# A change to a kernel

A Trainium2 kernel in raw Bass for eight cores. Each change is traced through the code before it is run; then its result is given, and at the end why.

## The inputs

From the reference program:

~~~python
D_MODEL = 1024
BATCH = 1
SEQ = 1024
DEPTH = 1
CHUNK = 64
MEM_LEN = 256
Q_BLOCK = 128
FOX_HEADS = 8
FOX_HEAD_DIM = 64
FOX_WIDTH = FOX_HEADS * FOX_HEAD_DIM
FORGET_BIAS = 2.0
SSM_GROUP = 16
SSM_WIDTH = 512
SSM_GROUPS = SSM_WIDTH // SSM_GROUP
SSM_STATE = 64
DT_MIN = 1e-3
DT_MAX = 1e-1
CA_HEADS = 8
CA_HEAD_DIM = 64
CA_WIDTH = CA_HEADS * CA_HEAD_DIM
CA_LEFT_CHUNKS = 8
CA_BAND = (CA_LEFT_CHUNKS + 1) * CHUNK
REL_MIN = -(CHUNK - 1)
REL_MAX = 4 * CHUNK
N_REL = REL_MAX - REL_MIN + 1
N_BRANCH = 3
XA_HEADS = 4
XA_HEAD_DIM = D_MODEL // XA_HEADS
D_FF = 2816
CONV_WIDTH = 3
DN_ALPHA = (2 * DEPTH) ** 0.25
DN_BETA = (8 * DEPTH) ** -0.25
LN_EPS = 1e-5
NEG_INF = -1e30
_SPLITS = (FOX_WIDTH, FOX_WIDTH, FOX_WIDTH, FOX_HEADS, SSM_WIDTH,
           CA_WIDTH, CA_WIDTH, CA_WIDTH, D_MODEL, D_MODEL, D_MODEL)
N_IN = sum(_SPLITS)
kernel_name = "hybrid_fox_s5_chunkattn_deepnorm"
~~~

The reference program's inputs, by name, type and shape, before any split over the cores:

~~~text
x: float32 [1, 1024, 1024]
mem: float32 [1, 256, 1024]
w_in: float32 [1, 1024, 6664]
b_in: float32 [1, 6664]
ssm_lambda_re: float32 [1, 32, 64]
ssm_lambda_im: float32 [1, 32, 64]
ssm_log_dt: float32 [1, 32]
ssm_b_re: float32 [1, 32, 64, 16]
ssm_b_im: float32 [1, 32, 64, 16]
ssm_c_re: float32 [1, 32, 16, 64]
ssm_c_im: float32 [1, 32, 16, 64]
ssm_d: float32 [1, 512]
ca_rel_bias: float32 [1, 8, 320]
w_fox_o: float32 [1, 512, 1024]
w_ssm_glu: float32 [1, 512, 2048]
w_ca_o: float32 [1, 512, 1024]
w_o: float32 [1, 1024, 1024]
xa_wq: float32 [1, 1024, 1024]
xa_wkv: float32 [1, 1024, 2048]
xa_wo: float32 [1, 1024, 1024]
ffn_w_up: float32 [1, 1024, 5632]
ffn_conv_w: float32 [1, 3, 2816]
ffn_conv_b: float32 [1, 2816]
ffn_w_down: float32 [1, 2816, 1024]
ln_g: float32 [1, 3, 1024]
ln_b: float32 [1, 3, 1024]
~~~

## The kernel

This version passes the check below. Parts that the changes do not touch are left out, as marked.

~~~python
from contextlib import ExitStack
import concourse.bass as bass
from concourse import mybir
F32 = mybir.dt.float32
F32R = mybir.dt.float32r
BF16 = mybir.dt.bfloat16
ALU = mybir.AluOpType
ACT = mybir.ActivationFunctionType
AXX = mybir.AxisListType.X
CORES = 8
P = 128
D = 1024
S = 1024
KD = D // P
HALF = 512
HD = 64
HEADS = 8
PAIRS = HEADS // 2
QN = S // CORES
HALO = 2
OWN = QN + HALO
NX = S + HALO
PRIOR = NX - OWN
NPB = PRIOR // P
K0 = HALO
CA0 = NX - OWN - 8 * 64 - 64 + HALO
CAK = NX - CA0
CAQ = 640
CAH = 576
MEM = 256
XH_HEADS = 4
# ... lines 32 to 37 left out
LOWEST = -3.0e38
# ... lines 39 to 43 left out
ST = 16
# ... lines 45 to 47 left out
STAGES = (("su", 2), ("fk", 2), ("fv", 2), ("ck", 2), ("cv", 2), ("fq", 2), ("cq", 2), ("gs", 4),
# ... lines 49 to 58 left out
PAIR_LIST = []
for _name, _count in STAGES[5:]:
    if _name in ("glu", "foxo", "cao"):
        PAIR_LIST += [(_name, j, [2 * SLOT0[_name] + j]) for j in range(2 * _count)]
    elif _name == "down":
# ... lines 64 to 67 left out
PAIR0 = {}
for _m, (_name, _j, _) in enumerate(PAIR_LIST):
    PAIR0.setdefault(_name, _m)
PAIR_PIECE = {m: pcs for m, (_, _, pcs) in enumerate(PAIR_LIST)}
STAGE_PAIRS = {n: [m for m, (s, _, _) in enumerate(PAIR_LIST) if s == n] for n, _ in STAGES[5:]}
# ... lines 73 to 83 stand in the diff
    return place, gate
HOME, HOME_GATE = homes()
def pair_bank(m):
# ... lines 87 to 92 stand in the diff
PAIR_BANK = [pair_bank(m) for m in range(len(PAIR_LIST))]
PAIR_BEFORE = [max((k for k in range(m) if PAIR_BANK[k] == PAIR_BANK[m]), default=None)
               for m in range(len(PAIR_LIST))]
ACT_EMPTIES = ("fq", "cq", "gs", "gate", "km", "vm", "vl", "xq")
# ... lines 97 to 103 stand in the diff
BLOCKS += [(1, "u", 1, b) for b in range(NPB)]
OUTER = 6
OWN0, U1 = NPB, NPB + 4
SU_BLOCKS = len(BLOCKS)
# ... lines 108 to 116 left out
for _j, (_s, _, _, _) in enumerate(BLOCKS):
    FIRST.setdefault(_s, _j)
N_BLOCKS = len(BLOCKS)
SPLIT_AFTER = {FIRST.get(_s + 1, N_BLOCKS) - 1: _s for _s in range(1, NA)}
SPLIT_AFTER[U1 + 2] = 0
def block_bank(j):
    return j if j < OUTER else (j - OUTER) % 4
# ... lines 124 to 130 stand in the diff
G_AFTER = {}
for _t, _b in enumerate([1, 1, 2, 2, 3, 3] + [4, 4, 5, 6, 7, 8, 9, 10, 10, 11]):
    G_AFTER.setdefault(FIRST[SLOT0["fk"] + 1] + _b, []).append(_t)
assert FIRST[SLOT0["fv"]] == FIRST[SLOT0["fk"] + 1] + 4
# ... lines 135 to 150 stand in the diff
def unit_width(u):
    kind, h = UNITS[u]
    return S if kind == "fox" else CAH if h < 0 else CAQ
def turns(u):
    kind, h = UNITS[u]
    if kind == "fox":
        cols = [(P * b, b) for b in range(8)]
    elif h < 0:
        cols = [(0, 0)] + [(64 + P * b, b + 1) for b in range(4)]
    else:
        cols = [(P * b, b) for b in range(5)]
    return [cols[:4], cols[4:]]
def hybrid_layer(nc, xT, x_own, memT, w_slots, w_ff, b_ff, b_cols, su_bias, valid_u, valid_k, fox_halo_mask,
                 ca_mask, ca_halo_mask, halo_on, g_row, b_row, back_count, lam_re, lam_im, log_dt, b_re, b_im, c_re, c_im,
                 ssm_d, rel, rel_halo, conv, ln_cols, cum_scratch, out):
    with ExitStack() as ctx:
        sem = lambda name: ctx.enter_context(nc.semaphore(name))
        base, KB = 16512, 1024
        def at(name, kb, cols, dt=F32):
            return nc.alloc_sbuf_tensor_at(name, [P, cols], dt, offset=base + int(kb * KB))
        XH, XL = at("XH", 0, KD * NX, F32R), at("XL", 32.25, KD * NX, F32R)
        WH, WL = at("WH", 80.5, RING * PC, F32R), at("WL", 96.5, RING * PC, F32R)
        KTF, VF = at("KTF", 112.5, PAIRS * S), at("VF", 128.5, 8 * HALF)
        KTC, VC = at("KTC", 144.5, PAIRS * CAK), at("VC", 155.5, 6 * HALF)
# ... lines 175 to 189 left out
        IDN, ONES = at("IDN", 184, P), at("ONES", 184.5, P)
        IDB, CMB = at("IDB", 185, P, BF16), at("CMB", 185.25, P, BF16)
        BC, WARM = at("BC", 185.5, 52), at("WARM", 185.71875, 1)
        CONV, LNC = at("CONV", 185.75, FF_TILES * 4), at("LNC", 186.125, 4 * KD)
        DC = at("DC", 186.375, 8)
        MX = at("MX", 186.5, 8)
        UOWN = at("UOWN", 186.5625, PAIRS * OWN)
# ... lines 197 to 201 left out
        VK8 = at("VK8", 203.25, S)
        VROW, SUB = at("VROW", 203.25, PRIOR), at("SUB", 191.25, HALF)
        VROWR, SUBH, SUBL = at("VROWR", 161, PRIOR, F32R), at("SUBH", 193.25, HALF, F32R), at("SUBL", 164.5, HALF, F32R)
        BACKN = at("BACKN", 167, P)
        WFF = at("WFF", 207.25, 64)
        T4, YG = at("T4", 199.25, 4 * OWN), at("YG", 201.3125, 4 * OWN)
        P4, HH = at("P4", 203.375, 4 * OWN), at("HH", 205.4375, 4 * OWN)
# ... lines 209 to 224 stand in the diff
        MRAW = at("MRAW", 197, KD * MEM)
        KM, VM = at("KM", 157.5, KD * MEM), at("VM", 16, 2 * D)
        QX, OXP = at("QX", 24.25, KD * OWN), at("OXP", 28.5, KD * OWN)
        SX, PTX = at("SX", 57, XH_HEADS * MEM), at("PTX", 39, 2 * 2 * OWN)
        MXX = at("MXX", 56, 4 * (XH_HEADS + 1))
        SXH, HTX = at("SXH", 41.25, MEM), at("HTX", 42.25, 2 * 8)
        QBX = at("QBX", 42.5, 64)
# ... lines 232 to 238 left out
        PS = ctx.enter_context(nc.psum_tensor("PS", [P, 8 * HALF], F32))
        bank = lambda b: PS[:, b * HALF:(b + 1) * HALF]
# ... lines 241 to 247 left out
        ktf, ktc, vf, vc = v3(KTF, PAIRS, S), v3(KTC, PAIRS, CAK), v3(VF, 8, HALF), v3(VC, 6, HALF)
        pt = v4(PT, 2, 8, OWN)
# ... lines 250 to 260 left out
        params, wff_loaded, sub_loaded = sem("params_loaded"), sem("ff_weights_loaded"), sem("su_bias_loaded")
        sub_hi, sub_lo = sem("su_bias_hi"), sem("su_bias_lo")
        xraw = [sem(f"x_loaded{k}") for k in range(KD)]
        x_hi, x_lo, wff_hi, wff_lo = sem("x_hi"), sem("x_lo"), sem("ff_hi"), sem("ff_lo")
        raw = [sem(f"w_loaded{b}") for b in range(len(RAWS))]
        w0_hi, w0_lo, w_hi, w_lo = sem("w_first_hi"), sem("w_first_lo"), sem("w_hi"), sem("w_lo")
        rates, ff_lo = sem("rates_loaded"), sem("forget_remainders")
        pair_done, pr_act, pr_dve = sem("pair_done"), sem("pair_emptied_by_act"), sem("pair_emptied_by_dve")
        pool_set, wff_clear, consts = sem("pool_set"), sem("ff_weights_cleared"), sem("consts_built")
        su, sa = sem("setup_dve"), sem("setup_act")
        ff_done, cum_out = sem("forget_logits_done"), sem("cum_stored")
        blk_done, blk_free = sem("block_done"), sem("block_copied")
        bt_turned, bt_copied = sem("bt_turned"), sem("bt_copied")
        mags, tt_ready, tt_turned, tj_copied = (sem("magnitudes"), sem("table_ready"), sem("table_turned"),
                                                sem("table_copied"))
        g_done, g_mult, g_used, h0 = sem("g_done"), sem("g_mult"), sem("g_used"), sem("start_state")
        bu, turned, yadd, scanned, back, h_ready, ch, y_done = (
            sem("scan_" + n) for n in ("bu", "turned", "yadd", "scanned", "back", "state", "ch", "y_done"))
        xres_loaded = sem("own_x_loaded")
        qbd_ready = sem("q_halo_ready")
# ... lines 281 to 288 stand in the diff
            "turned", "t_copied", "halo_cols", "pv", "o_copied"))
        ffs, ffa, cum_ready, b_ready = (sem("forget_logs"), sem("forget_softplus"), sem("cum_ready"),
                                        sem("b_matrices"))
        y_act = sem("ssm_gelu")
        merged, mem_loaded = sem("merged"), sem("mem_loaded")
        dv = sem("dve_chain")
        lns = [{n: sem(f"ln{k}_{n}") for n in ("mean", "centred", "squared", "var", "veps", "sqrt", "rstd",
                                               "normed0", "normed", "scaled0",
                                               "scaled", "masked")} for k in range(2)]
        ln3 = {n: sem("ln3_" + n) for n in ("params", "turned", "copied", "stats", "step", "sqrt", "ready",
                                              "normed", "scaled", "shifted")}
        xa = {n: sem("xa_" + n) for n in ("q_halo", "s", "max", "nmax", "exp", "rsum", "p", "t", "copied",
                                          "halo_cols", "pv", "out")}
        conv_step, gelu_done = sem("conv_step"), sem("gelu_done")
        out_stored = sem("out_stored")
# ... lines 304 to 306 left out
        def split_hi(act, q):
# ... lines 308 to 312 left out
            act.activation(wh(q), raw_piece(q), ACT.Copy).then_inc(w_hi, 1)
# ... lines 314 to 320 left out
        def emptied(m):
            return (pr_act if PAIR_LIST[m][0] in ACT_EMPTIES else pr_dve), emptied_count(m)
# ... lines 323 to 330 left out
        def pe_pair(pe, m, x, ready=None):
# ... lines 332 to 335 left out
            for f in range(2):
                for k in range(nk):
# ... lines 338 to 340 left out
                    c0 = k % 4 * 256 + f * P
# ... lines 342 to 369 left out
        def pe_own(pe, j):
# ... lines 371 to 374 left out
            for k in range(KD):
                w = raw_piece(2 * s + k // 4)
                c0 = k % 4 * 256 + a % 2 * P
# ... lines 378 to 407 left out
        def act_block(act, j):
            s, kind, a, b = BLOCKS[j]
            src = bank(block_bank(j))
# ... lines 411 to 414 left out
            else:
                dst, n, scale, col = {"o": (uown[:, a, :], OWN, 1.0, "su"),
# ... lines 417 to 469 left out
        def dve_scan(dve, k):
# ... lines 471 to 501 left out
            if k >= SCAN_LAG and (k - SCAN_LAG) % 4 == 3:
                i = (k - SCAN_LAG) // 4
                dve.wait_ge(ch, 4 * i + 4)
                dve.scalar_tensor_tensor(uown[:, i, :], uown[:, i, :], DC[:, i:i + 1],
                                         bank(7)[:, 0:OWN], ALU.mult,
                                         ALU.add).then_inc(y_done, 1)
        def pool_scan(pool, k):
# ... lines 509 to 516 left out
            if k:
# ... lines 518 to 521 left out
                if j >= 2:
                    pool.wait_ge(ch, j - 1)
                pool.tensor_tensor(HH[:, h:h + OWN], p4(0), p4(1), ALU.subtract)
# ... lines 525 to 659 stand in the diff
                mm = pe.matmul(dst[:, 0:w], ONES[:, :], src[:, k, :], start=(k == 0), stop=(k == KD - 1))
            mm.then_inc(done, 1)
        halves_of = lambda h: slice(4 * h, 4 * h + 4)
# ... lines 663 to 730 left out
        km, vm = v3(KM, KD, MEM), v3(VM, 2, D)
# ... lines 732 to 748 left out
            dve.tensor_scalar(x_col(r, 1, u), x_col(r, 0, u), -1.0, None, ALU.mult).then_inc(xa["nmax"], 1)
        def act_x_exp(act, u):
            r = x_rows(u)
            act.wait_ge(xa["nmax"], u + 1)
            act.activation(x_prob(u)[r, :], bank(X_BANK[u])[r, 0:MEM], ACT.Exp, bias=x_col(r, 1, u),
                           accum_out=x_col(r, 2, u)).then_inc(xa["exp"], 1)
# ... lines 755 to 770 left out
        def act_x_turn(act, u):
            src = bank(XT_BANK[u % 2])[:, 0:2 * P].rearrange("p (b q) -> p b q", q=P)
# ... lines 773 to 831 left out
            dve.tensor_scalar(stat(2), stat(1), LN_EPS, None, ALU.add).then_inc(ln3["step"], 1)
# ... lines 833 to 859 left out
        def _(sp_):
# ... lines 861 to 879 left out
            for k in range(KD):
                sp_.dma_start(XRAW[:, k * NX:(k + 1) * NX], xT[k]).then_inc(xraw[k], 16)
                c0 = k * 256
# ... lines 883 to 891 left out
        def _(pool):
# ... lines 893 to 898 left out
            pool.memset(CT[:, :], 0.0).then_inc(pool_set, 1)
            pool.wait_ge(pool_set, 1)
# ... lines 901 to 911 left out
            assert len(small) == N_SMALL
            pool.wait_ge(xraw[X_AHEAD], 32)
            for dst, src in small:
                pool.dma_start(dst, src).then_inc(params, 16)
            pool.wait_ge(cum_ready, 1)
            pool.dma_start(cum_scratch, FFE[0:8, :]).then_inc(cum_out, 16)
            for k in range(ST + 1):
                pool_scan(pool, k)
# ... lines 920 to 970 stand in the diff
                cp = pool.tensor_copy(QBX[:, 8 * c + c // 2:8 * c + c // 2 + 5:4], qx[:, c, 0:HALO])
            cp.then_inc(xa["q_halo"], 1)
            for h in range(XH_HEADS):
                pool.wait_ge(xa["copied"], 1)
                if h >= 2:
                    pool.wait_ge(xa["pv"], h - 1)
                src = HTX[:, :].rearrange("p (b q h) -> p b q h", q=HALO, h=XH_HEADS)
                pool.tensor_copy(ptx[:, h % 2, :, 0:HALO], src[:, :, :, h]).then_inc(xa["halo_cols"], 1)
            pool.wait_ge(xa["s"], XH_HEADS + 1)
            for dst, src in ((GROW, g_row), (BROW, b_row)):
                pool.dma_start(dst[:, :], src.partition_broadcast(P)).then_inc(ln3["params"], 16)
# ... lines 982 to 984 left out
        def _(act):
            act.dma_start(WFF[:, :], w_ff).then_inc(wff_loaded, 16)
            for dst, src in ((SP[:, 0:16], lam_re), (SP[:, 16:32], lam_im), (SP[:, 32:48], log_dt)):
                act.dma_start(dst, src).then_inc(rates, 16)
# ... lines 989 to 992 left out
            act.activation(wf[:, :, 0:8], v3(WFF, KD, 8), ACT.Copy).then_inc(wff_hi, 1)
            for k in range(KD):
                act.wait_ge(xraw[k], 32)
                act.activation(xh[:, k, :], XRAW[:, k * NX:(k + 1) * NX], ACT.Copy).then_inc(x_hi, 1)
                act.activation(w0_slice(wh, k), w0_slice(raw_piece, k), ACT.Copy).then_inc(w0_hi, 1)
                if k == 0:
                    act.wait_ge(rates, 48)
                    act.activation(spv(4), spv(2), ACT.Exp).then_inc(sa, 1)
                elif k == 1:
                    act.wait_ge(su, EXP_STEP)
                    act.activation(spv(6), spv(5), ACT.Exp).then_inc(sa, 1)
# ... lines 1004 to 1023 left out
            act.activation(FFE[0:8, :], FFE[0:8, :], ACT.Exp, scale=-1.0).then_inc(ffa, 1)
            act.wait_ge(ffa, 1)
            act.activation(FFE[0:8, :], FFE[0:8, :], ACT.Ln, bias=DC[0:8, 5:6]).then_inc(ffa, 1)
            def copy_bt():
                for c in range(2):
                    act.wait_ge(bt_turned, c + 1)
                    act.activation(BT[:, c * HALF:(c + 1) * HALF], bank(6 + c), ACT.Copy).then_inc(bt_copied, 1)
            def copy_table(n):
                g = TABLE_GROUPS - 1 - n
                act.wait_ge(tt_turned, n + 1)
                act.activation(TJ[:, g * HALF:(g + 1) * HALF], bank(4 + n % 4), ACT.Copy).then_inc(tj_copied, 1)
# ... lines 1035 to 1046 left out
            act.wait_ge(y_done, PAIRS)
            act.activation(UOWN[:, :], UOWN[:, :], ACT.Gelu_apprx_tanh).then_inc(y_act, 1)
            def after_pair(m):
                stage, j, _ = PAIR_LIST[m]
                two = slice(2 * j, 2 * j + 2)
                if stage not in ACT_EMPTIES and stage != "glu":
                    return
# ... lines 1054 to 1059 stand in the diff
                                            bias=BC[:, c:c + 1])
                    cp.then_inc(pr_act, 1)
                elif stage in ("gs", "gate"):
                    for f in range(2):
                        t = gate_tile(m) + f
                        c = B_COL["gate"] + t
# ... lines 1066 to 1071 stand in the diff
                elif stage == "xq":
                    act.activation(qx[:, two, :], ps, ACT.Copy).then_inc(pr_act, 1)
                else:
                    c = j + (len(STAGE_PAIRS["vm"]) if stage == "vl" else 0)
                    act.activation(vm[:, :, c * 256:(c + 1) * 256], ps, ACT.Copy).then_inc(pr_act, 1)
            for m in STAGE_PAIRS["fq"] + STAGE_PAIRS["cq"]:
# ... lines 1078 to 1092 stand in the diff
                if j == 0:
                    act_ln_begin(act, 0, rt, sq, OWN)
                elif j == 1:
                    act_ln_sqrt(act, 0, OWN)
                    act_ln_scale(act, 0, rt, xf, OWN)
            for m in STAGE_PAIRS["xq"]:
                after_pair(m)
# ... lines 1100 to 1120 left out
        def _(pe):
# ... lines 1122 to 1159 left out
            def filler(m):
                stage = PAIR_LIST[m][0]
                if stage == "glu":
                    pe.wait_ge(y_act, 1)
                    pe_pair(pe, m, uown)
                elif stage == "foxo":
                    pe.wait_ge(o_copied, PAIRS)
                    pe_pair(pe, m, of)
                elif stage == "cao":
                    pe.wait_ge(o_copied, 2 * PAIRS)
                    pe_pair(pe, m, oc)
                else:
                    pe_pair(pe, m, xres)
            pe.wait_ge(blk_free, N_BLOCKS)
# ... lines 1174 to 1188 stand in the diff
                dst = pair_out(m, 256)
                wait_banks(pe, m)
                wait_loaded(pe, m)
                for f in range(2):
                    for k in range(KD):
                        w = raw_piece(PAIR_PIECE[m][k // 4])[:, k % 4 * 256:(k % 4 + 1) * 256]
                        fs = slice(f * P, (f + 1) * P)
                        a, b = (w[:, fs], mraw[:, k, :]) if PAIR_LIST[m][0] == "km" else (mraw[:, k, fs], w)
                        mm = pe.matmul(dst[:, f, :], a, b, start=(k == 0), stop=(k == KD - 1))
                mm.then_inc(pair_done, 1)
            pe.wait_ge(mem_loaded, 16)
            for m in STAGE_PAIRS["km"]:
                memory_pair(m)
            for m in STAGE_PAIRS["wo"]:
# ... lines 1203 to 1211 left out
            pe.wait_ge(*emptied(PAIR0["xq"] + 3))
# ... lines 1213 to 1231 left out
        def _(dve):
# ... lines 1233 to 1383 left out
            def start_state():
# ... lines 1385 to 1389 left out
                last = lambda c: vt[:, :, c, P - 1:P].to_broadcast([P, ST, NPB])
# ... lines 1391 to 1432 left out
            def after_pair(m):
                stage, j, _ = PAIR_LIST[m]
                two = slice(2 * j, 2 * j + 2)
                if stage in ACT_EMPTIES:
                    return
                if stage == "down":
                    dve_down(dve, m)
                    return
                ps = pair_out(m)
                wait_pair(dve, m)
                if stage == "glu":
                    g, t = gates[:, 8 + j, :], tg[:, j % 2, 0, :]
                    dve.wait_ge(glu_sig, j + 1)
                    if j == 0:
                        dve.wait_ge(*emptied(STAGE_PAIRS["gs"][-1]))
                    STT(tg[:, j % 2, 1, :], t, 1.0, ps[:, 0, :], ALU.add, ALU.mult).then_inc(pr_dve, 1)
                    dve.wait_ge(*emptied(m))
                    chain(STT(g, g, 1.0, tg[:, j % 2, 1, :], ALU.add, ALU.mult))
                elif stage == "foxo":
                    g = gates[:, two, :]
                    if j == 0:
                        dve.wait_ge(*emptied(STAGE_PAIRS["gate"][-1]))
                    STT(g, g, 1.0, ps, ALU.add, ALU.mult).then_inc(pr_dve, 1)
                    dve.wait_ge(*emptied(m))
                    chain(STT(g, gates[:, 8 + 2 * j:10 + 2 * j, :], 0.5, g, ALU.mult, ALU.add))
                elif stage == "cao":
                    g = gates[:, 16 + 2 * j:18 + 2 * j, :]
                    STT(g, g, 1.0, ps, ALU.add, ALU.mult).then_inc(pr_dve, 1)
                    dve.wait_ge(*emptied(m))
                    TT(mgd[:, two, :], g, gates[:, two, :], ALU.add).then_inc(merged, 1)
                elif stage == "wo":
                    STT(rt[:, two, :], xres[:, two, :], DOUBLED * ALPHA, ps, ALU.mult, ALU.add).then_inc(pr_dve, 1)
                else:
                    STT(rt[:, two, :], xf[:, two, :], ALPHA, ps, ALU.mult, ALU.add).then_inc(pr_dve, 1)
            def halo_queries(kind, q):
                dve.wait_ge(*emptied(PAIR0["fq" if kind == "fox" else "cq"] + 1))
# ... lines 1469 to 1490 stand in the diff
            for j, m in enumerate(STAGE_PAIRS["vm"]):
                after_pair(m)
                if j == 0:
                    dve_ln_begin(dve, 0, rt, OWN)
                elif j == 1:
                    dve_ln_end(dve, 0, rt, xf, OWN, chain)
            for m in STAGE_PAIRS["xq"]:
                after_pair(m)
# ... lines 1499 to 1502 left out
            for m in STAGE_PAIRS["xo"]:
# ... lines 1504 to 1507 left out
            for i, m in enumerate(STAGE_PAIRS["up"]):
# ... lines 1509 to 1522 left out
                TT(hp[:, i, :], GL[:, i % 2 * QN:(i % 2 + 1) * QN], ps[:, 1, HALO:OWN], ALU.mult).then_inc(pr_dve, 1)
# ... lines 1524 to 1526 left out
def kernel(**inputs):
# ... lines 1528 to 1534 left out
    part = {n: (w_in[:, a:b], b_in[a:b]) for n, a, b in
            zip(("fq", "fk", "fv", "ff", "su", "cq", "ck", "cv", "gate"), cuts, cuts[1:])}
    def piece(w, k, c):
        rows = w[k * P:(k + 4) * P, c]
# ... lines 1539 to 1541 left out
    glu, up, dn, kv = g["w_ssm_glu"][0], g["ffn_w_up"][0], g["ffn_w_down"][0], g["xa_wkv"][0]
# ... lines 1543 to 1550 left out
        elif name in ("gs", "gate"):
            pieces += [piece(mats["gate"], k, span(j + (4 if name == "gs" or j >= 4 else 0)))
                       for j in range(count) for k in (0, 4)]
        elif name in ("foxo", "cao"):
# ... lines 1555 to 1590 left out
    for c in range(CORES):
        first = QN * (c + 1) - NX
# ... lines 1593 to 1608 left out
    args = {k[3:]: nc.dram_tensor(k, a.shape, mybir.dt.from_np(a.dtype), kind="ExternalInput").ap()
            for k, a in maps[0].items()}
    args["cum_scratch"] = nc.dram_tensor("cum_scratch", (8, S), F32, kind="Internal").ap()
    args["out"] = nc.dram_tensor("out_dram", (QN, D), F32, kind="ExternalOutput").ap()
# ... lines 1613 to 1615 left out
~~~

## The check

Each version is built for the chip and then run in the instruction-level simulator with its race detector on. The run must end, and the outputs must be finite and agree with the reference within bounds. A version can fail by a data race, a semaphore race, a deadlock, NaN or inf, wrong values, a read of memory that it has not written, or a refusal by the build. The simulator fills memory that was never written with NaN and refuses most reads of bytes that still belong to an earlier tile.

## Change 1, to the kernel above

~~~diff
--- before.py
+++ after.py
@@ -73,11 +73,11 @@
 SLOT_END = {q // 2: m for m, pcs in PAIR_PIECE.items() for q in pcs}
 def ring_place(q):
     return q % RING
-EXTRA_HOMES = ((8, PAIR0["km"] - 1), (9, PAIR0["km"] - 1), (10, PAIR0["km"] - 1), (11, PAIR0["km"] - 1),
+EXTRA_HOMES = ((7, PAIR0["cao"]), (8, PAIR0["km"] - 1), (9, PAIR0["km"] - 1), (10, PAIR0["km"] - 1), (11, PAIR0["km"] - 1),
                (12, PAIR0["vl"]), (13, PAIR0["xo"]))
 def homes():
     place, gate = {n: n % RAW_A for n in range(NA)}, {}
-    free = [(-1, b) for b in range(8)] + sorted((m, b) for b, m in EXTRA_HOMES)
+    free = [(-1, b) for b in range(7)] + sorted((m, b) for b, m in EXTRA_HOMES)
     for n in range(NA, N_SLOTS):
         gate[n], place[n] = free.pop(0)
         free = sorted(free + [(SLOT_END[n], place[n])])
@@ -87,6 +87,8 @@
     name, j, _ = PAIR_LIST[m]
     if name == "vl":
         return 2
+    if name in ("gs", "glu", "gate", "foxo", "cao"):
+        return (2, 4, 5)[m % 3]
     if name in ("up", "down"):
         return 4 + (m - PAIR0["up"]) % 4
     return 4 + m % 2
@@ -97,7 +99,6 @@
 def emptied_count(m):
     act = PAIR_LIST[m][0] in ACT_EMPTIES
     return sum((PAIR_LIST[k][0] in ACT_EMPTIES) == act for k in range(m + 1))
-T_BANK = (2, 6)
 X_BANK, XT_BANK, XV_BANK = (0, 1, 4, 5, 6), (7, 6), (0, 1)
 CK_CHUNK = CAK // 2
 BLOCKS = [(0, "u", 0, b) for b in range(NPB)] + [(f // 2, "o", f, 0) for f in range(4)]
@@ -124,7 +125,7 @@
 def bank_before(j):
     return max((i for i in range(j) if block_bank(i) == block_bank(j)), default=None)
 SCAN_LAG = 3
-XRES_TILES = 4
+XRES_TILES, MBH_TILES, MBT_TILES = 4, 8, 12
 assert KD * OWN <= XRES_TILES * 2 * VN
 TABLE_GROUPS = ST // 2
 TURN_AFTER = {FIRST[SLOT0["fk"] + 1] + _h: range(4 * _h, 4 * _h + 4) for _h in range(2)}
@@ -135,16 +136,22 @@
 SCAN_AFTER = {FIRST[SLOT0["fv"] + 1] + 4 + 5 * k // 4: k for k in range(ST + SCAN_LAG)}
 UNITS = [("fox", -1)] + [("fox", h) for h in range(HEADS)] + [("ca", -1)] + [("ca", h) for h in range(HEADS)]
 N_UNITS = len(UNITS)
+STEPS = [[0]] + [[2 * i + 1, 2 * i + 2] for i in range(PAIRS)]
+STEPS += [[HEADS + 1 + u for u in step] for step in STEPS]
 FIRST_FILL = STAGE_PAIRS["gs"][0]
-_fill = STAGE_PAIRS["gs"][1:] + STAGE_PAIRS["glu"] + STAGE_PAIRS["gate"] + STAGE_PAIRS["foxo"][:2]
-FILL_COUNT = (N_UNITS - 1) * [1] + [4]
-assert len(FILL_COUNT) == N_UNITS and sum(FILL_COUNT) == len(_fill)
-FILL = [_fill[sum(FILL_COUNT[:u]):sum(FILL_COUNT[:u + 1])] for u in range(N_UNITS)]
+_gs, _glu, _gate, _foxo = (STAGE_PAIRS[n] for n in ("gs", "glu", "gate", "foxo"))
+FILL = [(_gs[1:2], _gs[2:3]), (_gs[3:4], _glu[0:2]), (_glu[2:3], _glu[3:5]), (_glu[5:6], _glu[6:8]),
+        (_gate[0:1], _gate[1:2]), (_gate[2:3], _gate[3:4]), (_gate[4:5], _gate[5:6]), (_gate[6:7], _gate[7:8]),
+        (_foxo[0:1], _foxo[1:2]), (_foxo[2:3], _foxo[3:4])]
+assert len(FILL) == len(STEPS)
+assert [m for xy in FILL for part in xy for m in part] == _gs[1:] + _glu + _gate + _foxo
 B_COL = {"fk": 0, "ck": 4, "fv": 8, "cv": 12, "su": 16, "fq": 20, "cq": 24, "gate": 28}
 N_SMALL = 12
 EXP_STEP, SIN_STEP = 3, 14
 FFC = 40
 X_AHEAD = 5
+HW = P // PAIRS
+MB_RING = 4
 def gate_tile(m):
     stage, j, _ = PAIR_LIST[m]
     return KD + 2 * j if stage == "gs" or j >= 4 else 2 * j
@@ -209,16 +216,17 @@
         RAWS = [at(f"RAW{b}", kb, 2048) for b, kb in enumerate(
             (64.5, 72.5, 80.5, 96.5, 88.5, 104.5, 0, 8, 175.75, 189, 133.5, 141.5, 197, 16))]
         SB = at("SB", 16, 2 * S)
-        MB = at("MB", 24, 2 * S)
+        MB = [at(f"MB{b}", kb, S) for b, kb in enumerate((24, 28, 8, 12))]
         PT = at("PT", 32, 2 * 8 * OWN)
-        SBH, MBH = at("SBH", 40.25, S), at("MBH", 44.25, S)
+        SBH = at("SBH", 40.25, S)
+        MBH, MBT = at("MBH", 171.625, S), at("MBT", 175.75, S)
         HT = at("HT", 48.25, 2 * P)
         GATES = at("GATES", 49.5, 24 * OWN)
         TG = at("TG", 62, 2 * 2 * OWN)
         QF, QC = at("QF", 175.75, PAIRS * OWN), at("QC", 177.8125, PAIRS * OWN)
         OF, OC = at("OF", 179.875, PAIRS * OWN), at("OC", 181.9375, PAIRS * OWN)
         XRES = at("XRES", 167.5, KD * OWN)
-        QBD = {"fox": at("QBDF", 205.3125, 64), "ca": at("QBDC", 205.5625, 64)}
+        QBD = {"fox": at("QBDF", 205.3125, PAIRS * HW), "ca": at("QBDC", 205.8125, PAIRS * HW)}
         CAM, CAMH = at("CAM", 188.75, CAQ), at("CAMH", 191.25, CAH)
         MGD = at("MGD", 112.5, KD * OWN)
         RT, SQ = at("RT", 125, KD * OWN), at("SQ", 129.25, KD * OWN)
@@ -281,8 +289,9 @@
         glu_sig = sem("glu_sigmoid")
         masks_in, halo_in, halo_ready, ca_ready = (sem("chunk_masks_loaded"), sem("halo_bias_loaded"),
                                                    sem("halo_bias_ready"), sem("ca_bias_ready"))
-        mb_fox = [sem("fox_rows0"), sem("fox_rows1")]
-        mb_ca = [sem("ca_bias0"), sem("ca_bias1")]
+        mb_fox = [sem(f"fox_rows{b}") for b in range(MB_RING)]
+        mb_ca = [sem(f"ca_bias{b}") for b in range(MB_RING)]
+        halo_clear = sem("halo_bias_cleared")
         s_ready, s_sum, nmax, exp_done, rsum, p_ready = (sem("att_" + n) for n in (
             "scores", "summed", "nmax", "exp", "rsum", "p_ready"))
         t_ready, t_copied, ht_copied, pv, o_copied = (sem("att_" + n) for n in (
@@ -525,135 +534,156 @@
                 pool.tensor_tensor(HH[:, h + OWN:h + 2 * OWN], p4(2), p4(3), ALU.add).then_inc(h_ready, 1)
         head_index = lambda u: u - 1 if UNITS[u][0] == "fox" else u - 2
         unit_of_head = lambda v: v + 1 if v < HEADS else v + 2
-        def score_rows(u):
-            return slice(0, 16) if UNITS[u][1] < 0 else slice(0, P)
+        score_col = lambda u: 0 if UNITS[u][1] < 0 or UNITS[u][1] % 2 == 0 else 6 * HALF
+        turn_bank = lambda u, g: bank(score_col(u) // HALF + g)
+        def halo_rows(t, r):
+            q, e = divmod(r, 2)
+            return t[HEADS * q + e:HEADS * q + HEADS:2, :]
         def prob_tile(u):
             return SBH[:, :] if UNITS[u][1] < 0 else SB[:, head_index(u) % 2 * S:(head_index(u) % 2 + 1) * S]
-        def pe_scores(pe, u):
-            kind, h = UNITS[u]
-            n = unit_width(u)
+        def pe_scores(pe, step):
+            units = STEPS[step]
+            kind, h = UNITS[units[0]]
+            n = unit_width(units[0])
             q, keys = (qf, ktf) if kind == "fox" else (qc, ktc)
-            if u:
-                pe.wait_ge(s_sum, u)
+            if step:
+                pe.wait_ge(t_copied, 2 * units[0])
+            if step == 1:
+                pe.wait_ge(y_done, PAIRS)
             if h < 0:
                 pe.wait_ge(qbd_ready, 1 if kind == "fox" else 2)
+                for c in range(0, n, HALF):
+                    w = min(HALF, n - c)
+                    for p in range(PAIRS):
+                        g = slice(HW * p, HW * p + HW)
+                        mm = pe.matmul(PS[g, c:c + w], QBD[kind][:, g], keys[:, p, c:c + w], start=True, stop=True)
+                mm.then_inc(s_ready, 1)
+                return
+            p = h // 2
+            k0 = 0 if kind == "fox" else CAK - CAQ
             for c in range(0, n, HALF):
                 w = min(HALF, n - c)
-                if h < 0:
-                    for p in range(PAIRS):
-                        mm = pe.matmul(PS[0:16, c:c + w], QBD[kind][:, 16 * p:16 * p + 16],
-                                       keys[:, p, c:c + w], start=(p == 0), stop=(p == PAIRS - 1))
-                else:
-                    p, hh = divmod(h, 2)
-                    r = slice(HD * hh, HD * hh + HD)
-                    k0 = 0 if kind == "fox" else CAK - CAQ
-                    diagonal = kind == "fox" and c + w == n
-                    mm = pe.matmul(PS[:, c:c + w], q[r, p, HALO:OWN], keys[r, p, k0 + c:k0 + c + w],
-                                   start=True, stop=not diagonal)
-            if kind == "fox" and h >= 0:
-                mm = pe.matmul(PS[:, n - P:n], IDB[:, :], CMB[:, :], start=False, stop=True)
-            mm.then_inc(s_ready, 1)
+                last = c + w == n
+                for u in units:
+                    r = slice(HD * (UNITS[u][1] % 2), HD * (UNITS[u][1] % 2) + HD)
+                    c0 = score_col(u) + c
+                    mm = pe.matmul(PS[:, c0:c0 + w], q[r, p, HALO:OWN], keys[r, p, k0 + c:k0 + c + w],
+                                   start=True, stop=(kind != "fox" or not last))
+                    if last and kind != "fox":
+                        mm.then_inc(s_ready, 1)
+            if kind == "fox":
+                for u in units:
+                    c0 = score_col(u) + n
+                    pe.matmul(PS[:, c0 - P:c0], IDB[:, :], CMB[:, :], start=False, stop=True).then_inc(s_ready, 1)
         def pe_turn(pe, u, g):
             if g == 0:
                 pe.wait_ge(p_ready, u + 1)
-            if u:
-                pe.wait_ge(t_copied, 2 * u - 1 + g)
             src = prob_tile(u)
             for i, (col, _) in enumerate(turns(u)[g]):
-                mm = pe.transpose(bank(T_BANK[g])[:, i * P:(i + 1) * P], src[:, col:col + P], IDN[:, :])
+                mm = pe.transpose(turn_bank(u, g)[:, i * P:(i + 1) * P], src[:, col:col + P], IDN[:, :])
             mm.then_inc(t_ready, 1)
         def act_turn(act, u, g):
             kind, h = UNITS[u]
             blocks = turns(u)[g]
             n, b0 = len(blocks), blocks[0][1]
-            src = bank(T_BANK[g])[:, 0:n * P].rearrange("p (b q) -> p b q", q=P)
+            src = turn_bank(u, g)[:, 0:n * P].rearrange("p (b q) -> p b q", q=P)
             act.wait_ge(t_ready, 2 * u + g + 1)
             if h < 0:
                 c0 = (0 if kind == "fox" else P) + 16 * b0
-                act.activation(HT[:, c0:c0 + 16 * n].rearrange("p (b q) -> p b q", q=16), src[:, :, 0:16],
+                act.activation(HT[:, c0:c0 + 16 * n].rearrange("p (b g r) -> p b g r", g=PAIRS, r=4),
+                               src.rearrange("p b (g r) -> p b g r", r=HW)[:, :, :, 0:4],
                                ACT.Copy).then_inc(t_copied, 1)
             else:
-                v = head_index(u)
-                if g == 0 and v >= 2:
-                    act.wait_ge(pv, v - 1)
-                act.activation(pt[:, v % 2, b0:b0 + n, HALO:OWN], src, ACT.Copy).then_inc(t_copied, 1)
-        def pool_halo_cols(pool, v):
-            kind, h = UNITS[unit_of_head(v)]
-            pool.wait_ge(t_copied, 2 if kind == "fox" else 2 * (HEADS + 2))
-            if v >= 2:
-                pool.wait_ge(pv, v - 1)
-            c0, n, b0 = (0, 8, 0) if kind == "fox" else (P, 4, 1)
-            src = HT[:, c0 + 16 * b0:c0 + 16 * (b0 + n)].rearrange("p (b q h) -> p b q h", q=HALO, h=HEADS)
-            pool.tensor_copy(pt[:, v % 2, 0:n, 0:HALO], src[:, :, :, h]).then_inc(ht_copied, 1)
-        def pe_values(pe, u):
-            kind, h = UNITS[u]
-            if h < 0:
+                i = head_index(u) // 2
+                if i and g == 0:
+                    act.wait_ge(pv, 2 * i)
+                act.activation(pt[:, h % 2, b0:b0 + n, HALO:OWN], src, ACT.Copy).then_inc(t_copied, 1)
+        def pool_halo_cols(pool, i):
+            fox = i < PAIRS
+            pool.wait_ge(t_copied, 2 if fox else 2 * (HEADS + 2))
+            if i:
+                pool.wait_ge(pv, 2 * i)
+            c0, n, b0 = (0, 8, 0) if fox else (P, 4, 1)
+            src = HT[:, c0 + 16 * b0:c0 + 16 * (b0 + n)].rearrange("p (b g q e) -> p g e b q", g=PAIRS, q=HALO, e=2)
+            pool.tensor_copy(pt[:, :, 0:n, 0:HALO], src[:, i % PAIRS]).then_inc(ht_copied, 1)
+        def pe_values(pe, step):
+            units = STEPS[step]
+            kind = UNITS[units[0]][0]
+            if len(units) == 1:
                 return
-            v = head_index(u)
-            i, hh = divmod(v, 2)
-            pe.wait_ge(t_copied, 2 * u + 2)
-            pe.wait_ge(ht_copied, v + 1)
-            if i and hh == 0:
+            i = head_index(units[0]) // 2
+            pe.wait_ge(t_copied, 2 * units[1] + 2)
+            pe.wait_ge(ht_copied, i + 1)
+            if i:
                 pe.wait_ge(o_copied, i)
-            rows, cols = slice(HD * hh, HD * hh + HD), slice(HD * h, HD * h + HD)
-            p_ = pt[:, v % 2]
-            if kind == "fox":
-                for b in range(8):
-                    mm = pe.matmul(bank(3)[rows, 0:OWN], vf[:, b, cols], p_[:, b, :], start=(b == 0),
-                                   stop=(b == 7))
-            else:
-                for b in range(4):
-                    pe.matmul(bank(3)[rows, 0:OWN], vc[:, b + 1, cols], p_[:, b, :], start=(b == 0),
-                              stop=False)
-                first = HT[0:64, P:P + 16].rearrange("p (q h) -> p q h", q=HALO)
-                pe.matmul(bank(3)[rows, 0:HALO], vc[0:64, 0, cols], first[:, :, h], start=False,
-                          stop=False)
-                mm = pe.matmul(bank(3)[rows, HALO:OWN], vc[:, 5, cols], p_[:, 4, HALO:OWN],
-                               start=False, stop=True)
-            mm.then_inc(pv, 1)
-        def act_values(act, u):
-            kind, h = UNITS[u]
-            if h < 0 or h % 2 == 0:
+            first = HT[0:64, P:P + 16].rearrange("p (g q e) -> p g q e", g=PAIRS, q=HALO)
+            for b in range(8 if kind == "fox" else 6):
+                for u in units:
+                    h = UNITS[u][1]
+                    hh = h % 2
+                    rows, cols = slice(HD * hh, HD * hh + HD), slice(HD * h, HD * h + HD)
+                    p_ = pt[:, hh]
+                    if kind == "fox":
+                        mm = pe.matmul(bank(3)[rows, 0:OWN], vf[:, b, cols], p_[:, b, :], start=(b == 0),
+                                       stop=(b == 7))
+                        last = b == 7
+                    elif b < 4:
+                        mm = pe.matmul(bank(3)[rows, 0:OWN], vc[:, b + 1, cols], p_[:, b, :], start=(b == 0),
+                                       stop=False)
+                        last = False
+                    elif b == 4:
+                        mm = pe.matmul(bank(3)[rows, HALO:OWN], vc[:, 5, cols], p_[:, 4, HALO:OWN],
+                                       start=False, stop=False)
+                        last = False
+                    else:
+                        mm = pe.matmul(bank(3)[rows, 0:HALO], vc[0:64, 0, cols], first[:, h // 2, :, hh], start=False,
+                                       stop=True)
+                        last = True
+                    if last:
+                        mm.then_inc(pv, 1)
+        def act_values(act, step):
+            units = STEPS[step]
+            if len(units) == 1:
                 return
-            v = head_index(u)
-            i, p = v // 2, h // 2
-            act.wait_ge(pv, v + 1)
+            kind, h = UNITS[units[0]]
+            i, p = head_index(units[0]) // 2, h // 2
+            act.wait_ge(pv, 2 * i + 2)
             dst, c = (of, B_COL["fv"] + p) if kind == "fox" else (oc, B_COL["cv"] + p)
             act.activation(dst[:, p, :], bank(3)[:, 0:OWN], ACT.Identity,
                            bias=BC[:, c:c + 1]).then_inc(o_copied, 1)
         def dve_rowmax(dve, u):
             kind, h = UNITS[u]
-            n, b, r = unit_width(u), u % 2, score_rows(u)
+            n, b, c0 = unit_width(u), u % 2, score_col(u)
             if h < 0:
                 dve.wait_ge(halo_ready, 1 if kind == "fox" else 2)
-                bias = MBH[r, 0:n]
+                bias = MBH[:, 0:n]
             else:
                 v = head_index(u)
                 if kind == "fox":
-                    dve.wait_ge(mb_fox[v % 2], 16 * (v // 2 + 1))
+                    dve.wait_ge(mb_fox[v % MB_RING], 16 * (v // MB_RING + 1))
                 else:
                     dve.wait_ge(ca_ready, v - HEADS + 1)
-                bias = MB[:, v % 2 * S:v % 2 * S + n]
+                bias = MB[v % MB_RING][:, 0:n]
+                if v >= 2:
+                    dve.wait_ge(t_ready, 2 * (unit_of_head(v - 2) + 1))
             dve.wait_ge(s_ready, u + 1)
-            if u >= 2:
-                dve.wait_ge(t_ready, 2 * (u - 1))
-            dve.tensor_tensor_reduce(prob_tile(u)[r, 0:n], PS[r, 0:n], bias, 1.0, LOWEST, ALU.add, ALU.max,
-                                     MX[r, b:b + 1]).then_inc(s_sum, 1)
+            dve.tensor_tensor_reduce(prob_tile(u)[:, 0:n], PS[:, c0:c0 + n], bias, 1.0, LOWEST, ALU.add, ALU.max,
+                                     MX[:, b:b + 1]).then_inc(s_sum, 1)
             dve.wait_ge(s_sum, u + 1)
-            dve.tensor_scalar(MX[r, 2 + b:3 + b], MX[r, b:b + 1], -1.0, None, ALU.mult).then_inc(nmax, 1)
+            dve.tensor_scalar(MX[:, 2 + b:3 + b], MX[:, b:b + 1], -1.0, None, ALU.mult).then_inc(nmax, 1)
         def act_exp(act, u):
-            n, b, r = unit_width(u), u % 2, score_rows(u)
-            x = prob_tile(u)[r, 0:n]
+            n, b = unit_width(u), u % 2
+            x = prob_tile(u)[:, 0:n]
             act.wait_ge(nmax, u + 1)
-            act.activation(x, x, ACT.Exp, bias=MX[r, 2 + b:3 + b],
-                           accum_out=MX[r, 4 + b:5 + b]).then_inc(exp_done, 1)
+            act.activation(x, x, ACT.Exp, bias=MX[:, 2 + b:3 + b],
+                           accum_out=MX[:, 4 + b:5 + b]).then_inc(exp_done, 1)
         def dve_normalise(dve, u):
-            n, b, r = unit_width(u), u % 2, score_rows(u)
-            x = prob_tile(u)[r, 0:n]
+            n, b = unit_width(u), u % 2
+            x = prob_tile(u)[:, 0:n]
             dve.wait_ge(exp_done, u + 1)
-            dve.reciprocal(MX[r, 6 + b:7 + b], MX[r, 4 + b:5 + b]).then_inc(rsum, 1)
+            dve.reciprocal(MX[:, 6 + b:7 + b], MX[:, 4 + b:5 + b]).then_inc(rsum, 1)
             dve.wait_ge(rsum, u + 1)
-            dve.tensor_scalar(x, x, MX[r, 6 + b:7 + b], None, ALU.mult).then_inc(p_ready, 1)
+            dve.tensor_scalar(x, x, MX[:, 6 + b:7 + b], None, ALU.mult).then_inc(p_ready, 1)
         def pe_sums(pe, dst, src, w, ready, done):
             pe.wait_ge(*ready)
             for k in range(KD):
@@ -920,51 +950,64 @@
                 if k == XRES_TILES:
                     pool.dma_start(XRES[:, :].rearrange("p (k t) -> p k t", k=KD),
                                    x_own.rearrange("k p t -> p k t")).then_inc(xres_loaded, 16)
+                if k == MBH_TILES:
+                    pool.memset(MBH[:, :], 0.0).then_inc(halo_clear, 1)
+                    pool.wait_ge(halo_clear, 1)
+                    pool.wait_ge(cum_out, 16)
+                    for r in range(4):
+                        pool.dma_start(MBH[r:P:HW, :], cum_scratch[r % 2:HEADS:2, :]).then_inc(halo_in, 16)
+                if k == MBT_TILES:
+                    pool.memset(MBT[:, :], 0.0).then_inc(halo_clear, 1)
+                    pool.wait_ge(halo_clear, 2)
+                    for r in range(4):
+                        pool.dma_start(MBT[r:P:HW, :], halo_rows(fox_halo_mask, r)).then_inc(halo_in, 16)
+            pool.wait_ge(halo_in, 128)
+            pool.tensor_tensor(MBH[:, :], MBH[:, :], MBT[:, :], ALU.add).then_inc(halo_ready, 1)
             pool.wait_ge(y_done, PAIRS)
             pool.dma_start(CAM[:, :], ca_mask).then_inc(masks_in, 16)
-            pool.dma_start(CAMH[0:16, :], ca_halo_mask).then_inc(masks_in, 16)
+            pool.memset(CAMH[:, :], 0.0).then_inc(halo_clear, 1)
+            pool.wait_ge(halo_clear, 3)
+            for r in range(4):
+                pool.dma_start(CAMH[r:P:HW, :], halo_rows(ca_halo_mask, r)).then_inc(masks_in, 16)
             pool.memset(QBD["fox"][:, :], 0.0)
             pool.memset(QBD["ca"][:, :], 0.0).then_inc(pool_set, 1)
-            pool.dma_start(MRAW[:, :].rearrange("p (k t) -> p k t", k=KD),
-                           memT.rearrange("k p t -> p k t")).then_inc(mem_loaded, 16)
             pool.wait_ge(blk_done, N_BLOCKS)
-            pool.memset(SBH[:, :], 0.0).then_inc(pool_set, 1)
-            pool.wait_ge(cum_out, 16)
-            for q in range(HALO):
-                pool.dma_start(MBH[8 * q:8 * q + 8, :], cum_scratch).then_inc(halo_in, 16)
-            pool.dma_start(MB[0:16, S:2 * S], fox_halo_mask).then_inc(halo_in, 16)
             def rows(v):
-                if v >= 2:
-                    pool.wait_ge(s_sum, unit_of_head(v - 2) + 1)
-                b = v % 2
+                b = v % MB_RING
+                if v >= MB_RING:
+                    pool.wait_ge(s_sum, unit_of_head(v - MB_RING) + 1)
                 if v < HEADS:
-                    pool.dma_start(MB[:, b * S:(b + 1) * S],
-                                   cum_scratch[v:v + 1, :].partition_broadcast(P)).then_inc(mb_fox[b], 16)
+                    pool.dma_start(MB[b][:, :], cum_scratch[v:v + 1, :].partition_broadcast(P)).then_inc(mb_fox[b], 16)
                 else:
-                    pool.dma_start(MB[:, b * S:b * S + CAQ], rel[v - HEADS]).then_inc(mb_ca[b], 16)
-                    pool.wait_ge(masks_in, 32)
-                    pool.wait_ge(mb_ca[b], 16 * ((v - HEADS) // 2 + 1))
-                    pool.tensor_tensor(MB[:, b * S:b * S + CAQ], MB[:, b * S:b * S + CAQ], CAM[:, :],
-                                       ALU.add).then_inc(ca_ready, 1)
-            rows(0)
-            pool.wait_ge(halo_in, 48)
-            pool.tensor_tensor(MBH[0:16, :], MBH[0:16, :], MB[0:16, S:2 * S], ALU.add).then_inc(halo_ready, 1)
-            pool.wait_ge(halo_ready, 1)
-            rows(1)
-            pool.wait_ge(s_sum, 1)
-            pool.dma_start(MBH[0:16, 0:CAH], rel_halo).then_inc(halo_in, 16)
-            pool.wait_ge(halo_in, 64)
-            pool.wait_ge(masks_in, 32)
-            pool.tensor_tensor(MBH[0:16, 0:CAH], MBH[0:16, 0:CAH], CAMH[0:16, :],
-                               ALU.add).then_inc(halo_ready, 1)
-            for v in range(2 * HEADS):
-                pool_halo_cols(pool, v)
-                if v + 2 < 2 * HEADS:
-                    rows(v + 2)
+                    pool.dma_start(MB[b][:, 0:CAQ], rel[v - HEADS]).then_inc(mb_ca[b], 16)
+            def mask_rows(v):
+                b = v % MB_RING
+                pool.wait_ge(masks_in, 80)
+                pool.wait_ge(mb_ca[b], 16 * ((v - HEADS) // MB_RING + 1))
+                pool.tensor_tensor(MB[b][:, 0:CAQ], MB[b][:, 0:CAQ], CAM[:, :], ALU.add).then_inc(ca_ready, 1)
+            for v in range(MB_RING):
+                rows(v)
+            for i in range(HEADS):
+                pool_halo_cols(pool, i)
+                for v in range(2 * i + MB_RING, min(2 * i + MB_RING + 2, 2 * HEADS)):
+                    rows(v)
+                if i == 0:
+                    pool.wait_ge(s_sum, 1)
+                    for r in range(4):
+                        pool.dma_start(MBH[r:P:HW, 0:CAH], halo_rows(rel_halo, r)).then_inc(halo_in, 16)
+                elif i == 1:
+                    pool.wait_ge(halo_in, 192)
+                    pool.wait_ge(masks_in, 80)
+                    pool.tensor_tensor(MBH[:, 0:CAH], MBH[:, 0:CAH], CAMH[:, :], ALU.add).then_inc(halo_ready, 1)
+                    pool.dma_start(MRAW[:, :].rearrange("p (k t) -> p k t", k=KD),
+                                   memT.rearrange("k p t -> p k t")).then_inc(mem_loaded, 16)
+                for v in range(2 * i + 2, 2 * i + 4):
+                    if HEADS <= v < 2 * HEADS:
+                        mask_rows(v)
             pool.wait_ge(pv, 2 * HEADS)
             pool.memset(SXH[:, :], 0.0)
             pool.memset(QBX[:, :], 0.0).then_inc(pool_set, 1)
-            pool.wait_ge(pool_set, 4)
+            pool.wait_ge(pool_set, 3)
             pool_ln_end(pool, 0, rt, OWN)
             pool.wait_ge(*emptied(PAIR0["xq"] + 3))
             for c in range(KD):
@@ -1054,6 +1097,8 @@
                 wait_pair(act, m)
                 ps = pair_out(m, 256 if stage in ("km", "vm", "vl") else OWN)
                 if stage in ("fq", "cq"):
+                    if m == 0:
+                        act.wait_ge(halo_ready, 1)
                     for f in range(2):
                         c = B_COL[stage] + 2 * j + f
                         cp = act.activation((qf if stage == "fq" else qc)[:, 2 * j + f, :], ps[:, f, :], ACT.Identity,
@@ -1066,6 +1111,8 @@
                         cp = act.activation(gates[:, t, :], ps[:, f, :], ACT.Tanh, bias=BC[:, c:c + 1], scale=0.5)
                     cp.then_inc(pr_act, 1)
                 elif stage == "glu":
+                    if j >= 2:
+                        act.wait_ge(*emptied(m - 2))
                     act.activation(tg[:, j % 2, 0, :], ps[:, 1, :], ACT.Tanh, scale=0.5).then_inc(glu_sig, 1)
                 elif stage == "km":
                     act.activation(km[:, two, :], ps, ACT.Copy, scale=0.0625).then_inc(pr_act, 1)
@@ -1078,15 +1125,19 @@
                 after_pair(m)
             act_exp(act, 0)
             after_pair(FIRST_FILL)
-            for u in range(N_UNITS):
-                act_turn(act, u, 0)
-                act_turn(act, u, 1)
-                if u + 1 < N_UNITS:
-                    act_exp(act, u + 1)
-                for m in FILL[u]:
+            for step, (before, behind) in enumerate(FILL):
+                for u in STEPS[step]:
+                    act_turn(act, u, 0)
+                    act_turn(act, u, 1)
+                for m in before:
                     after_pair(m)
-                act_values(act, u)
-            for m in STAGE_PAIRS["foxo"][2:] + STAGE_PAIRS["cao"] + STAGE_PAIRS["km"] + STAGE_PAIRS["wo"]:
+                if step + 1 < len(STEPS):
+                    for u in STEPS[step + 1]:
+                        act_exp(act, u)
+                act_values(act, step)
+                for m in behind:
+                    after_pair(m)
+            for m in STAGE_PAIRS["cao"] + STAGE_PAIRS["km"] + STAGE_PAIRS["wo"]:
                 after_pair(m)
             for j, m in enumerate(STAGE_PAIRS["vm"]):
                 after_pair(m)
@@ -1174,15 +1225,18 @@
             pe_scores(pe, 0)
             filler(FIRST_FILL)
             pe.wait_ge(*emptied(PAIR0["cq"] + 1))
-            for u in range(N_UNITS):
-                if u + 1 < N_UNITS:
-                    pe_scores(pe, u + 1)
-                pe_turn(pe, u, 0)
-                pe_turn(pe, u, 1)
-                for m in FILL[u]:
+            for step, (before, behind) in enumerate(FILL):
+                for u in STEPS[step]:
+                    pe_turn(pe, u, 0)
+                    pe_turn(pe, u, 1)
+                for m in before:
                     filler(m)
-                pe_values(pe, u)
-            for m in STAGE_PAIRS["foxo"][2:] + STAGE_PAIRS["cao"]:
+                if step + 1 < len(STEPS):
+                    pe_scores(pe, step + 1)
+                pe_values(pe, step)
+                for m in behind:
+                    filler(m)
+            for m in STAGE_PAIRS["cao"]:
                 filler(m)
             mraw = v3(MRAW, KD, MEM)
             def memory_pair(m):
@@ -1469,22 +1523,25 @@
                 for h in range(HEADS):
                     p, hh = divmod(h, 2)
                     r = slice(HD * hh, HD * hh + HD)
-                    cp = dve.tensor_copy(QBD[kind][r, 16 * p + h:16 * p + h + 9:8], q[r, p, 0:HALO])
+                    cp = dve.tensor_copy(QBD[kind][r, HW * p + hh:HW * p + hh + 3:2], q[r, p, 0:HALO])
                 cp.then_inc(qbd_ready, 1)
             dve.wait_ge(pool_set, 2)
             for kind, q in (("fox", qf), ("ca", qc)):
                 halo_queries(kind, q)
-            dve.wait_ge(pool_set, 3)
             dve_rowmax(dve, 0)
             dve_normalise(dve, 0)
             after_pair(FIRST_FILL)
-            for u in range(N_UNITS):
-                if u + 1 < N_UNITS:
-                    dve_rowmax(dve, u + 1)
-                    dve_normalise(dve, u + 1)
-                for m in FILL[u]:
+            for step, (before, behind) in enumerate(FILL):
+                for m in before:
                     after_pair(m)
-            for m in STAGE_PAIRS["foxo"][2:] + STAGE_PAIRS["cao"]:
+                if step + 1 < len(STEPS):
+                    for u in STEPS[step + 1]:
+                        dve_rowmax(dve, u)
+                    for u in STEPS[step + 1]:
+                        dve_normalise(dve, u)
+                for m in behind:
+                    after_pair(m)
+            for m in STAGE_PAIRS["cao"]:
                 after_pair(m)
             for m in STAGE_PAIRS["km"] + STAGE_PAIRS["wo"]:
                 after_pair(m)
~~~

### Trace

1. Hunks in order.
- Homes: RAW7 (8 to 16 KiB) becomes free at `PAIR0["cao"]`, not at -1.
- Filler pairs rotate over banks 2, 4, 5; `T_BANK` goes.
- New `MBH_TILES` 8, `MBT_TILES` 12, `STEPS`, `FILL` in before/behind halves, `HW` 32, `MB_RING` 4.
- `MB` becomes four tiles at 24, 28, 8, 12; `MBH` moves to 171.625; `MBT` at 175.75; `QBD` is 128 columns.
- Semaphores: four each of `mb_fox`, `mb_ca`; `halo_clear`.
- Scores, turns, values and row maxima work on head pairs, all but the values in banks 0/1 and 6/7, with halo rows spread over four quadrants.
- Pool: masks built during the scan, `rows`/`mask_rows`, MRAW load later, `pool_set` wait 3.
- ACT: waits on `halo_ready` at m == 0 and on `emptied(m - 2)` for glu. PE, ACT and DVE loops follow `STEPS`.

2. Do the lists agree? `STEPS` starts with 5 entries, and its comprehension is evaluated before the extension, giving 10: [0],[1,2]..[7,8],[9],[10,11]..[16,17]. `FILL` has 4+4+2 = 10. Its pairs are gs 1-3, glu 0-7, gate 0-7, foxo 0-3 in order, as the assert demands.

3. Halo row layout. `QBD[kind][r, HW*p+hh:HW*p+hh+3:2]` puts query q of head 2p+hh in column 32p+2q+hh. Bias rows `MBH[r:P:HW]` take `cum_scratch[r % 2:HEADS:2]`, heads e, e+2, e+4, e+6: group p gets head 2p+e. `halo_rows` takes rows 8q+e+2p, the old order. The layouts match.

4. Does every row of the halo tile hold data, since the SBH memset and `pool_set` 3 wait are gone? Each p writes PS partitions 32p..32p+31 from 32 stationary columns, all memset before `pool_set` 2. Starts at 0, 32, 64, 96 are legal column tiles, and `start=True` clears only its own quadrant. MBH and CAMH are zeroed over 128 partitions first (`halo_clear` 1, 3). The row max then writes SBH[:, 0:n] fully. Idle rows give exp(0) = 1 and a finite sum. No NaN arises.

5. HT. The turn copy keeps r = 0..3 of each 32, so 16 columns per block ordered g, q, e. Pool reads `(b g q e) -> p g e b q` at group i % 4, giving (e, b, q), the shape of `pt[:, :, 0:n, 0:HALO]`. PE's `first[:, h // 2, :, hh]` reads the same order.

6. PSUM. Unit u's transposes land on its own score banks after `p_ready`, which follows the row max. The next scores wait `t_copied` 2*units[0]: step 1 waits 2, step 2 waits 6, step 5 waits 18, step 9 waits 32. All previous turn copies are done. Banks 6 and 7 are new for scores; step 1 waits `y_done` PAIRS, and DVE's read of bank 7 carries that increment. Even and odd heads use different row tiles, but in different banks. Fox groups end with the K=128 mask matmul per bank. Bank 2 is first used by m = 6, behind `scores(1)`.

7. Values. Heads 2p and 2p+1 interleave on quadrants 0-1 and 2-3 of bank 3. For ca, b = 0 opens with all 130 columns, and b = 4 and b = 5 add to the two parts. `o_copied` i guards reuse. ACT's `pv` 2i and Pool's `pv` 2i guard PT.

8. Semaphores. `halo_in`: 8 loads reach 128 before the add, then 4 more reach 192. `masks_in`: 1+4 loads reach 80. Both waits ask for the full total. `mb_fox[b]` reaches 16 then 32 for v = 0..3, 4..7; `mb_ca[b]` likewise. `pool_set` is 1, 2, 3, matching the new wait.

9. Can Pool deadlock? i=0: `t_copied` 2, then rows(4), (5) wait `s_sum` 2 and 3, step 1. i=1: `pv` 2, rows 6, 7 wait `s_sum` 4, 5; PE issued scores(2) before values(1). i=3: rows 10, 11, then masks 8, 9, needed only at step 6. i=4: `t_copied` 20 and `pv` 8; rows 12, 13 wait `s_sum` 11, 12, step 6, which needs masks 8, 9. i=5: `pv` 10; rows 14, 15 wait 13, 14, step 7, whose masks 10, 11 came at i=4. i=6 gives masks 14, 15. No cycle.

10. Can ACT's glu wait close a cycle? glu 2 (before, step 2) waits for DVE's glu 0 (behind, step 1). DVE reaches that after normalising step 2, whose exps ACT issued in step 1. glu 5 waits on glu 3 in the same manner. For the glu pairs, three-bank rotation needs m-3 emptied, which is always an earlier half-step.

11. SB and MX. Row max of v waits `t_ready` for head v-2: unit 3 waits 4, unit 4 waits 6. MX columns alternate u % 2; within a step the units differ in parity. Unit 3's accumulator write follows `nmax` 4, after unit 1's reciprocal. SBH for unit 9 follows `t_copied` 18.

12. SBUF homes. XRES ends at 167.5 + 4160 B = 171.5625; MBH occupies 171.625 to 175.625. MB[2], MB[3] lie on XH and RAW7: rows wait `blk_done` N_BLOCKS, and RAW7 waits for a cao pair, which PE starts only after `o_copied` 8. The two QBD tiles end at 206.3125, over HH, after `y_done`. MBT (175.75 to 179.75) shares QF and QC; ACT's `halo_ready` wait closes that.

13. MBH and MBT are filled while the scan runs, in space that the XRES assert shows to be released by scan tile. If tiles start at 167.5, MBH needs 8320 <= 64*VN, so VN >= 130, the same as XRES. MBT needs 12544 <= 96*VN, so VN >= 131. VN and that tensor's address are left out. At VN = 130 the last 16 words would touch tile 12. The printed lines show no failure.

14. MRAW is now loaded at i=1 over T4 and P4, after `y_done`, well before PE's `mem_loaded` wait. No wait in the printed code still asks `pool_set` for 4.

15. Weighing: counts, layouts and orders all close. The riskiest new access is the MBT memset at k == 12 over scan tables; its QF side is closed by `act.wait_ge(halo_ready, 1)`, its table side rests on unseen sizes. The forecast is a pass, with a data race there as the main alternative.

Verdict before the run: it passes the check (chance of passing: 77 in 100).

### Result

The version passed the check. It also gave the right result on a Trainium2 chip.

## Why change 1 passed

A near version failed with a data race:

~~~text
RaceCondition: Single-core race (core 0)
WRITE(TG_129) without proper synchronization with prior op READ(TG_129) which is DVE instruction #551, but this WRITE is only synchronized with DVE instructions through #550.
Prior Instruction I-5930 : DVE TensorScalarPtr wait:S[pair_emptied_by_act]>=8 out=[dt.float32@TG_129_set+130:[[520, 128], [1, 130]]] in=[dt.float32@TG_129_set:[[520, 128], [1, 130]], 1, dt.float32@PS_set+2560:[[4096, 128], [1, 130]]] op0=AluOpType.add reverse0=False op1=AluOpType.mult reverse1=False apply_transpose=False is_tensor_scalar_addr=False is_scalar_tensor_tensor=True is_tensor_tensor_scan=False negate_second_output=False  update:S[pair_emptied_by_dve]++1
[cut]
~~~

From that version to this one:

~~~diff
--- before.py
+++ after.py
@@ -1112,4 +1112,6 @@
                     cp.then_inc(pr_act, 1)
                 elif stage == "glu":
+                    if j >= 2:
+                        act.wait_ge(*emptied(m - 2))
                     act.activation(tg[:, j % 2, 0, :], ps[:, 1, :], ACT.Tanh, scale=0.5).then_inc(glu_sig, 1)
                 elif stage == "km":
~~~

The tightest place is the two-slot TG buffer beside the new bank rotation. ACT writes `tg[:, j % 2, 0, :]`, which DVE read for glu pair j-2. In the kernel before the change `return 4 + m % 2` gave pairs m and m-2 one bank, so `PAIR_BEFORE` likely made PE's pair m, and with it ACT's wait for the pair, follow DVE's emptying of m-2 (the body of `wait_banks` is left out). With `(2, 4, 5)[m % 3]` that reaches back only to m-3.

The message fits glu 0, m = 8: the wait for `pair_emptied_by_act` 8 counts 2 fq, 2 cq and 4 gs pairs, PS offset 2560 is bank 5 = (2, 4, 5)[8 % 3], and TG offset 0 is slot 0. The unnamed write is likely ACT's Tanh for glu 2, m = 10, in bank 4, last used by m = 7, which ACT itself empties. Its order against DVE stops at #550, likely the last normalise of step 2, seen through `p_ready`; the TG read #551 comes next.

`act.wait_ge(*emptied(m - 2))` waits for the `pr_dve` increment of that very read. It closes no cycle, because DVE's glu 0 depends only on work issued earlier. The deciding rule is the message's and the code's: a buffer that one engine reads and another engine then overwrites needs a wait that covers its last reader.

The trace in hindsight. The forecast was right. Step 6 is loose, since in a fox head only the bank of the last columns (1 or 7) ends with the mask matmul, while the first bank (0 or 6) is closed by its own score matmul. Step 10 came nearest: it showed that the glu wait cannot deadlock, and that the rotation needs only m-3 emptied, but never said that TG has two slots and that m-2's reader is what the wait protects. Step 15 named the MBT memset as the riskiest access instead. Steps 12 and 13 rested on left-out lines: XRES's release is a printed assert, but `VN` and the scan tables' address are not printed, so step 13's tile 12 remark is a guess. The result settles that doubt for this version: neither the MBT fill over the tables nor the `halo_ready` order raised a race, and the chip's result was right.

To carry over. When a change lengthens a PSUM bank rotation, list every SBUF buffer with fewer slots than the new rotation whose reuse was ordered only through the old bank wait, and find a wait that covers its last reader.
